# A change to a kernel

A Trainium2 kernel in Tile for eight cores. Each change is traced through the code before it is run; then its result is given, and at the end why.

## The inputs

From the reference program:

~~~python
D_MODEL = 1024
BATCH = 1
SEQ = 1024
DEPTH = 1
CHUNK = 64
LEFT_CHUNKS = 8
BAND = LEFT_CHUNKS + 1
N_MEM = 256
D_MIX = D_MODEL
ATT_HEADS = 8
ATT_HEAD_DIM = 64
D_ATT = ATT_HEADS * ATT_HEAD_DIM
CONV_GROUPS = 8
CONV_GROUP_DIM = 64
D_CONV = CONV_GROUPS * CONV_GROUP_DIM
CONV_W = 3
MAX_REL = 256
N_REL = 2 * MAX_REL + 1
D_IN_PROJ = 3 * D_ATT + 3 * D_CONV
X_HEADS = 4
X_HEAD_DIM = 128
D_X = X_HEADS * X_HEAD_DIM
N_EXPERTS = 32
TOP_K = 4
D_FF = D_MODEL
SWIGLU_LIMIT = 7.0
SWIGLU_ALPHA = 1.702
EXPERT_BLOCK = 128
EPS = 1e-6
NEG_INF = -1e30
kernel_name = "hybrid_chunk_attn_shortconv_memxattn_moe"
_drawn_inputs = setup_float32
def setup_float32(seed: int = 0) -> dict:
    key = jax.random.key(0)
    ks = jax.random.split(key, 26)
    f32 = jnp.float32
    def nrm(k, shape, scale):
        return jax.random.normal(k, shape, f32) * scale
    def gain(k, shape):
        return 1.0 + 0.1 * jax.random.normal(k, shape, f32)
    L = DEPTH
    return {
        "x": nrm(ks[0], (BATCH, SEQ, D_MODEL), 1.0),
        "mem": nrm(ks[1], (BATCH, N_MEM, D_MODEL), 1.0),
        "norm_mix_g": gain(ks[2], (L, D_MODEL)),
        "w_in": nrm(ks[3], (L, D_MODEL, D_IN_PROJ), D_MODEL ** -0.5),
        "q_norm_g": gain(ks[4], (L, ATT_HEAD_DIM)),
        "k_norm_g": gain(ks[5], (L, ATT_HEAD_DIM)),
        "rel_bias": nrm(ks[6], (L, ATT_HEADS, N_REL), 0.5),
        "conv_w": nrm(ks[7], (L, CONV_W, D_CONV), 0.5),
        "out_norm_a_g": gain(ks[8], (L, D_ATT)),
        "out_norm_b_g": gain(ks[9], (L, D_CONV)),
        "w_out": nrm(ks[10], (L, D_MIX, D_MODEL), D_MIX ** -0.5),
        "norm_xattn_g": gain(ks[11], (L, D_MODEL)),
        "norm_mem_g": gain(ks[12], (L, D_MODEL)),
        "w_xq": nrm(ks[13], (L, D_MODEL, D_X), D_MODEL ** -0.5),
        "w_xkv": nrm(ks[14], (L, D_MODEL, 2 * D_X), D_MODEL ** -0.5),
        "xq_norm_g": gain(ks[15], (L, X_HEAD_DIM)),
        "xk_norm_g": gain(ks[16], (L, X_HEAD_DIM)),
        "w_xo": nrm(ks[17], (L, D_X, D_MODEL), D_X ** -0.5),
        "norm_ffn_g": gain(ks[18], (L, D_MODEL)),
        "w_router": nrm(ks[19], (L, D_MODEL, N_EXPERTS), D_MODEL ** -0.5),
        "b_router": nrm(ks[20], (L, N_EXPERTS), 0.01),
        "w_gate_up": nrm(ks[21], (L, N_EXPERTS, D_MODEL, 2 * D_FF), D_MODEL ** -0.5),
        "b_gate_up": nrm(ks[22], (L, N_EXPERTS, 2 * D_FF), 0.02),
        "w_down": nrm(ks[23], (L, N_EXPERTS, D_FF, D_MODEL), D_FF ** -0.5),
        "b_down": nrm(ks[24], (L, N_EXPERTS, D_MODEL), 0.02),
    }
def setup_float32(seed=0):
    import zlib
    import numpy as np
    out = dict(_drawn_inputs(seed))
    spreads = {}
    factors = {'b_gate_up': 6.836, 'b_down': 7.877}
    for name, (base, spread) in spreads.items():
        noise = np.random.default_rng([zlib.crc32(name.encode()), seed]).standard_normal(out[name].shape)
        drawn = base * np.exp(spread * noise) if base else spread * noise
        out[name] = __import__('jax').numpy.asarray(drawn.astype(out[name].dtype))
    for name, factor in factors.items():
        out[name] = (out[name] * factor).astype(out[name].dtype)
    return out
def setup_inputs():
    return {k: jnp.asarray(v).astype(jnp.bfloat16) for k, v in setup_float32(0).items()}
~~~

## The kernel

This version passes the check below. Parts that the changes do not touch are left out, as marked.

~~~python
import concourse.bass as bass
from concourse import mybir
from concourse.libnrt import PhysicalAddress, logical_to_physical_core_id
from concourse.replica_groups import get_dma_mask_from_physical
BF = mybir.dt.bfloat16
F32 = mybir.dt.float32
H = mybir.dt.float16
I32 = mybir.dt.int32
U32 = mybir.dt.uint32
ALL = ("core_a", "core_b", "hbm")
A = mybir.AluOpType
AF = mybir.ActivationFunctionType
AX = mybir.AxisListType
GROUPS = [list(range(8))]
EPS = 1e-6
C = 256
NE = 4
def input_shard_spec():
    return {
        "x": (None, ALL, None),
        "rel_bias": (None, ALL, None),
        "conv_w": (None, None, ALL),
        "w_xkv": (None, None, ALL),
        "w_gate_up": (None, ALL, None, None),
        "b_gate_up": (None, ALL, None),
        "w_down": (None, ALL, None, None),
        "b_down": (None, ALL, None),
    }
def kernel(tc, ins, outs):
    nc = tc.nc
    V, S, PE, G = nc.vector, nc.scalar, nc.tensor, nc.gpsimd
# ... lines 32 to 37 left out
    dr = stack.enter_context(tc.tile_pool(name="dr", bufs=1, space=bass.MemoryType.DRAM))
    p1 = ExitStack()
    a = p1.enter_context(tc.sbuf_pool(name="a", bufs=1))
    b2 = p1.enter_context(tc.sbuf_pool(name="b2", bufs=2))
    ps = p1.enter_context(tc.psum_pool(name="ps", bufs=2))
    R2 = 10
    S.add_instruction(mybir.InstLoadActFuncSet(act_func_set_id=6, name=nc.get_next_instruction_name(), engine=mybir.EngineType.Activation))
    x_own = a.tile([128, 1024], BF, name="x_own")
    nc.sync.dma_start(out=x_own[:], in_=ins["x"][0])
    pid = nc.sync.partition_id()
    w_in_b = a.tile([128, 8, 384], BF, name="w_in_b", tag="w8")
# ... lines 49 to 52 left out
    gm_b = a.tile([128, 2, 8], BF, name="gm_b")
    for i, nm in enumerate(("norm_mix_g", "norm_mem_g")):
        nc.sync.dma_start(out=gm_b[:, i, :], in_=ins[nm][0].rearrange("(p k) -> p k", p=128))
    ones_f = top.tile([128, 128], F32, name="ones_f")
    V.memset(ones_f[:], 1.0)
    ident = top.tile([128, 128], BF, name="ident")
    ident_h = top.tile([128, 128], H, name="ident_h")
    G.affine_select(out=ident_h[:], in_=ones_f[:], pattern=[[-1, 128]], compare_op=A.is_equal, fill=0.0, base=0, channel_multiplier=1)
    G.tensor_copy(ident[:], ident_h[:])
    epst = top.tile([128, 1], F32, name="epst")
    V.memset(epst[:], EPS)
    def rstd(pool, src, scale, name, shape, eps=None, dt=F32, bufs=2):
        t = pool.tile(shape, F32, name=name + "_ln", tag="rs_ln" + str(shape), bufs=1)
        r = pool.tile(shape, dt, name=name + "_rs", tag="rs_rs" + str(shape) + str(dt), bufs=bufs)
        S.activation(t[:], src, AF.Ln, bias=(epst if eps is None else eps)[0:shape[0], :], scale=scale)
        S.activation(r[:], t[:], AF.Exp, scale=-0.5)
        return r
    def transpose_to(dst, src_t, evac, tag="tp"):
        tp = ps.tile([128, 8, 128], H, name="tp", tag="tp")
        for k in range(8):
            PE.transpose(tp[:, k, :], src_t[:, k::8], ident_h[:])
        evac(dst, tp)
    junk = a.tile([128, 1024], H, name="junk")
    hT2 = [a.tile([128, 8, 4, 128], H, name=f"hT{i}", tag=f"hTh{i}") for i in range(2)]
    hTo = b2.tile([128, 8, 128], H, name="hTo", tag="r2", bufs=R2)
    ss = a.tile([128, 2], F32, name="ss")
    S.activation(junk[:, 0:512], x_own[:, 0:512], AF.Square, accum_out=ss[:, 0:1])
    V.scalar_tensor_tensor(junk[:, 512:1024], x_own[:, 512:1024], 1.0, x_own[:, 512:1024], A.mult, A.mult, accum_out=ss[:, 1:2])
    ssum = a.tile([128, 1], F32, name="ssum")
    V.tensor_tensor(ssum[:], ss[:, 0:1], ss[:, 1:2], A.add)
    rx = rstd(b2, ssum[:], 1.0 / 1024, "rx", [128, 1])
    xn = b2.tile([128, 1024], H, name="xn", tag="r2", bufs=R2)
    V.tensor_scalar(xn[:], x_own[:], rx[:], None, A.mult)
    for i in range(2):
        tp = ps.tile([128, 8, 128], H, name="tp", tag="tp")
        for k in range(4):
            PE.transpose(tp[:, k, :], xn[:, 4 * i + k::8], ident_h[:])
        (V.tensor_copy if i == 0 else S.copy)(hTo[:, 4 * i:4 * i + 4, :], tp[:, 0:4, :])
    with tc.collective(replica_groups=GROUPS, shared_outs=[hT2[0][:], hT2[1][:]], sems=2) as cc:
        for i in range(2):
# ... lines 93 to 97 left out
    NOSYNC = mybir.DependencyInfo(mybir.DependencyClass.NoSync, mybir.DependencyReason.SCHED_ONLY)
    def later(i):
        tc.add_manual_dep(i.ins, trig.name, NOSYNC, reason="issue order")
    warm = ps.tile([128, 512], F32, name="warm", tag="mm")
    for _ in range(16):
        PE.matmul(warm[:], lhsT=ident_h[:], rhs=xn[:, 0:512], start=True, stop=True)
    anti = top.tile([128, 128], BF, name="anti")
    G.affine_select(out=anti[:], in_=ones_f[:], pattern=[[1, 128]], compare_op=A.is_equal, fill=0.0, base=-127, channel_multiplier=1)
    ustrict = top.tile([128, 128], BF, name="ustrict")
    G.affine_select(out=ustrict[:], in_=ones_f[:], pattern=[[1, 128]], compare_op=A.is_gt, fill=0.0, base=0, channel_multiplier=-1)
    ones_bf = top.tile([128, 128], BF, name="ones_bf")
    V.memset(ones_bf[:], 1.0)
    ones128 = top.tile([128, 128], BF, name="ones128")
    V.memset(ones128[:], 1.0 / 128)
    blk64 = top.tile([128, 128], BF, name="blk64")
# ... lines 113 to 115 left out
    blk512 = top.tile([128, 128], BF, name="blk512")
# ... lines 117 to 119 left out
    epsy = top.tile([128, 1], F32, name="epsy")
    V.memset(epsy[0:64, :], EPS)
    V.memset(epsy[64:128, :], EPS / 4096)
    iota_c = top.tile([128, C], F32, name="iota_c")
    G.iota(iota_c[:], [[1, C]], base=0, channel_multiplier=0, allow_small_or_imprecise_dtypes=True)
    iota_b = top.tile([128, C], BF, name="iota_b")
    G.tensor_copy(iota_b[:], iota_c[:])
    trash = top.tile([128, 2], F32, name="trash")
    G.iota(trash[:], [[128, 2]], base=1024, channel_multiplier=1, allow_small_or_imprecise_dtypes=True)
    info = top.tile([128, 8, NE, 5], BF, name="info")
# ... lines 130 to 132 left out
    scan01 = top.tile([128, NE, 8], F32, name="scan01")
    V.memset(scan01[:], 1.0)
    V.memset(scan01[:, :, 0:1], 0.0)
    def scale_rows(eng, dst, w, g, n):
        for k in range(n):
            eng.tensor_scalar(dst[:, k, :], w[:, k, :], g[:, k:k + 1], None, A.mult)
    ext = nc.dram_tensor("ext_bias", [768], BF)
# ... lines 140 to 143 left out
    for i in range(2):
        t = b2.tile([128, 1024], BF, name=f"mem{i}", tag="r2", bufs=R2)
# ... lines 146 to 148 left out
    w_xkv_b = b2.tile([128, 8, 128], BF, name="w_xkv_b", tag="r2", bufs=R2)
    later(G.memset(w_xkv_b[0:1, 0, 0:1], 0.0))
    nc.sync.dma_start(out=w_xkv_b[:], in_=ins["w_xkv"][0].rearrange("(p k) c -> p k c", p=128))
    par_b = a.tile([128, 24], BF, name="par_b")
    later(G.memset(par_b[:], 0.0))
# ... lines 154 to 161 left out
    bias = a.tile([128, 5, 128], BF, name="bias")
    later(G.memset(bias[0:1, :, 0:1], 0.0))
    nc.sync.dma_start(out=bias[:], in_=bass.AP(ext, 0, [[1, 128], [128, 5], [1, 128]]))
    par = a.tile([128, 24], F32, name="par")
    g_x, g_o, gqk, gxf, cw = par[:, 0:8], par[:, 8:16], par[:, 16:17], par[:, 17:19], par[:, 19:22]
    bguf = top.tile([128, NE, 16], F32, name="bguf")
    def after(dst, src):
        G.tensor_copy(dst, src)
    w_xq_b = a.tile([128, 8, 512], BF, name="w_xq_b", tag="w8")
    wo = ins["w_out"][0].rearrange("(h r p) n -> h p r n", h=2, p=64)
    w_xo = a.tile([128, 4, 1024], BF, name="w_xo", tag="w8b")
    x3 = top.tile([128, 1024], F32, name="x3")
    h3 = top.tile([128, 1024], H, name="h3")
    bdn = top.tile([128, NE, 8], BF, name="bdn")
    NQ = 4
    CW = 1024 // NQ
    zbufs = [dr.tile([1280, CW], BF, name=f"zbuf{i}") for i in range(NQ)]
    hbuf = dr.tile([1024, 1024], H, name="hbuf")
    zero = a.tile([128, 512], BF, name="zero")
    later(G.memset(zero[:], 0.0))
    wgu_t, wdn_t = [None] * NE, [None] * NE
    def after_act(dst, src):
        S.copy(dst, src)
    def load_gu(e, pool, tag, gate=None, after=after, dyn=None, n=8):
        wg = wgu_t[e] if n < 0 else pool.tile([128, 8, 2048], BF, name=f"wgu{e}", tag=tag)
        ks = range(n) if n > 0 else range(8 + n, 8)
        if gate is not None:
            for k in ks:
                after(wg[0:1, k, 0:1], gate)
        if dyn is None:
            src = ins["w_gate_up"][0, e].rearrange("(p k) n -> p k n", p=128)
        else:
            src = ins["w_gate_up"][0, bass.ds(dyn, 1)].rearrange("o (p k) n -> p (o k) n", p=128)
        for k in ks:
            nc.sync.dma_start(out=wg[:, k, :], in_=src[:, k, :])
        wgu_t[e] = wg
        return wg
    def load_dn(e, pool, tag, gate=None, after=after, dyn=None, n=4):
        wd = wdn_t[e] if n < 0 else pool.tile([128, 8, 1024], BF, name=f"wdn{e}", tag=tag)
        ks = range(0, 2 * n, 2) if n > 0 else range(8 + 2 * n, 8, 2)
        if gate is not None:
            for k in ks:
                after(wd[0:1, k, 0:1], gate)
        if dyn is None:
            src = ins["w_down"][0, e].rearrange("(p k) n -> p k n", p=128)
        else:
            src = ins["w_down"][0, bass.ds(dyn, 1)].rearrange("o (p k) n -> p (o k) n", p=128)
        for k in ks:
            nc.sync.dma_start(out=wd[:, k:k + 2, :], in_=src[:, k:k + 2, :])
        wdn_t[e] = wd
        return wd
    gz = a.tile([128, 1], F32, name="gz")
    V.tensor_scalar(gz[:], hTo[:, 7, 0:1], 0.0, None, A.mult)
    gm = a.tile([128, 2, 8], F32, name="gm")
    V.tensor_scalar(gm[:].rearrange("p i k -> p (i k)"), gm_b[:].rearrange("p i k -> p (i k)"), gz[:], None, A.add)
    g_mix, g_mem = gm[:, 0, :], gm[:, 1, :]
    w_in = a.tile([128, 8, 384], H, name="w_in", tag="w6")
    w_xkv = a.tile([128, 8, 128], H, name="w_xkv")
    scale_rows(V, w_in, w_in_b, g_mix, 8)
    mss = a.tile([128, 2], F32, name="mss")
# ... lines 222 to 226 left out
    g_ffn = a.tile([128, 1024], BF, name="g_ffn")
    later(G.memset(g_ffn[0:1, 0:1], 0.0))
    g_xb = a.tile([128, 1024], BF, name="g_xb")
    later(G.memset(g_xb[0:1, 0:1], 0.0))
    nc.sync.dma_start(out=g_xb[:], in_=bass.AP(ins["norm_xattn_g"], 0, [[0, 128], [1, 1024]]))
    nc.sync.dma_start(out=g_ffn[:], in_=bass.AP(ins["norm_ffn_g"], 0, [[0, 128], [1, 1024]]))
    w_r = a.tile([128, 8, 32], BF, name="w_r")
    later(G.memset(w_r[0:1, 0, 0:1], 0.0))
    nc.sync.dma_start(out=w_r[:], in_=ins["w_router"][0].rearrange("(p k) c -> p k c", p=128))
    b_r = a.tile([128, 32], BF, name="b_r")
    later(G.memset(b_r[0:1, 0:1], 0.0))
    nc.sync.dma_start(out=b_r[:], in_=bass.AP(ins["b_router"], 0, [[0, 128], [1, 32]]))
    G.dma_start(out=bguf[:], in_=ins["b_gate_up"][0].rearrange("e (p c) -> p e c", p=128))
    gk = a.tile([128, 1], F32, name="gk")
    V.tensor_scalar(gk[:], hT2[1][:, 0, 0, 0:1], 0.0, None, A.mult)
    qn = b2.tile([128, 1024], H, name="qn", tag="r2", bufs=R2)
    kn = b2.tile([128, 1024], H, name="kn", tag="r2", bufs=R2)
    vcg = b2.tile([128, 1024], H, name="vcg", tag="r2", bufs=R2)
    bgs = b2.tile([128, 1024], H, name="bgs", tag="r2", bufs=R2)
    u = a.tile([128, 1026], H, name="u")
    cdiag = a.tile([128, 3, 128], H, name="cdiag")
    vtok = b2.tile([128, 8, 128], H, name="vtok", tag="r2", bufs=R2)
    yT = a.tile([128, 1024], H, name="yT")
    AB = [ps.tile([128, 2, 512], F32, name="AB", tag="big") for _ in range(2)]
    Cc = [ps.tile([128, 512], F32, name="Cc", tag="mm") for _ in range(2)]
    def proj(kh, hf, ms=(2, 0, 1)):
        for m in ms:
            dst = {0: AB[hf][:, 0, :], 1: AB[hf][:, 1, :], 2: Cc[hf][:]}[m]
            for k in range(4):
                PE.matmul(dst, lhsT=w_in[:, 4 * kh + k, m * 128:(m + 1) * 128], rhs=hT2[kh][:, 4 * hf:4 * hf + 4, k, :], start=kh == 0 and k == 0, stop=kh == 1 and k == 3, skip_group_check=True)
    HF = [slice(hf * 512, hf * 512 + 512) for hf in range(2)]
    hi = slice(64, 128)
    msqs, rs, hms, sps, pts, pTs, yps = {}, {}, [], {}, {}, {}, {}
    def square(hf):
        sq = b2.tile([128, 512], BF, name="sq", tag="sq")
        S.activation(sq[:], AB[hf][:, 0, :], AF.Square)
        msqs[hf] = sq
    def meansq_r(hf):
        rs[hf] = rstd(b2, rs[hf][:], 1.0, "rqk", [128, 512], bufs=1)
    def meansq(hf, r=True):
        msq = ps.tile([128, 512], F32, name="msq", tag="tp")
        PE.matmul(msq[:], lhsT=blk64[:], rhs=msqs[hf][:], start=True, stop=True)
        rs[hf] = msq
        if r:
            meansq_r(hf)
    def evac_b(hf):
        S.copy(bgs[hi, HF[hf]], Cc[hf][0:64, :])
    def evac_v(hf):
        V.tensor_copy(vcg[:, HF[hf]], AB[hf][:, 1, :])
    def evac_u(hf):
        V.scalar_tensor_tensor(u[hi, 2 + hf * 512:514 + hf * 512], Cc[hf][hi, :], 1.0 / 64, vcg[hi, HF[hf]], A.mult, A.mult)
    def evac_qk(hf):
        V.scalar_tensor_tensor(qn[0:64, HF[hf]], AB[hf][0:64, 0, :], gqk[0:64, :], rs[hf][0:64, :], A.mult, A.mult)
        V.scalar_tensor_tensor(kn[0:64, HF[hf]], AB[hf][hi, 0, :], gqk[hi, :], rs[hf][hi, :], A.mult, A.mult)
    def vtr(hf):
        tp = ps.tile([128, 8, 128], H, name="tpv", tag="tp")
        for i in range(4):
            tb = 4 * hf + i
            PE.transpose(tp[:, i, :], vcg[:, tb * 128:(tb + 1) * 128], ident_h[:])
        V.tensor_copy(vtok[:, 4 * hf:4 * hf + 4, 0:64], tp[:, 0:4, 0:64])
    def mem_sq(i):
        S.activation(junk[:], ms_t[i][:], AF.Square, bias=gz[:], accum_out=mss[:, i:i + 1])
    def mem_norm():
        mrs = rstd(b2, mss[:], 1.0 / 1024, "rm", [128, 2])
        for i in range(2):
            hm = b2.tile([128, 1024], H, name="hm", tag="r2", bufs=R2)
            V.tensor_scalar(hm[:], ms_t[i][:], mrs[:, i:i + 1], None, A.mult)
            hms.append(hm)
    def nkj(b):
        nk = min(b, 4) + 1
        return nk, 5 - nk
    def scores(b):
        nk, j0 = nkj(b)
        if b == 1:
            sp = (sps["t"], 512)
        else:
            t = ps.tile([128, 512], F32, name="sp2", tag="tp") if b == 2 else ps.tile([128, 1024], F32, name="sp", tag="big")
            sps["t"] = t
            sp = (t, 0)
        t, o = sp
        sps[b] = sp
        q_b = qn[:, b * 128:(b + 1) * 128]
        at = lambda j, n=1: t[:, o + (j - j0) * 128:o + (j - j0 + n) * 128]
        for j in range(j0, 5):
            first = (j - j0) % 4 == 0
            PE.matmul(at(j), lhsT=bias[:, 4 - j, :], rhs=anti[:], start=first, stop=False, skip_group_check=True)
        kb = (b - nk + 1) * 128
        n1 = min(nk, 4)
        PE.matmul(at(j0, n1), lhsT=q_b, rhs=kn[:, kb:kb + n1 * 128], start=False, stop=True, skip_group_check=True)
        if nk == 5:
            PE.matmul(at(4), lhsT=q_b, rhs=kn[:, b * 128:(b + 1) * 128], start=False, stop=True, skip_group_check=True)
    def soft(b):
        nk, j0 = nkj(b)
        t, o = sps[b]
        src = t[:, o:o + nk * 128]
        negm = b2.tile([128, 1], F32, name="negm", tag="negm", bufs=3)
        V.tensor_reduce(negm[:], src, AX.X, A.max, negate=True)
        pt = b2.tile([128, 640], H, name="pt", tag="pt", bufs=3)
        S.activation(pt[:, 0:nk * 128], src, AF.Exp, bias=negm[:])
        pts[b] = pt
    def ptr(b):
        nk, j0 = nkj(b)
        tp = ps.tile([128, 1024], H, name="tpp", tag="tp")
        for j in range(nk):
            PE.transpose(tp[:, j * 128:(j + 1) * 128], pts[b][:, j * 128:(j + 1) * 128], ident_h[:])
        pT = b2.tile([128, 640], H, name="pT", tag="pT")
        V.tensor_copy(pT[:, 0:nk * 128], tp[:, 0:nk * 128])
        pTs[b] = pT
    def pv(b):
        nk, j0 = nkj(b)
        yp = ps.tile([128, 128], F32, name="yp", tag="mm")
        for j in range(nk):
            PE.matmul(yp[:], lhsT=vtok[:, b - nk + 1 + j, :], rhs=pTs[b][:, j * 128:(j + 1) * 128], start=j == 0, stop=j == nk - 1)
        yps[b] = yp
    def fin_l(b):
        ld = b2.tile([64, 128], F32, name="ld", tag="ld")
        S.activation(ld[:], yps[b][hi, :], AF.Ln)
        S.activation(ld[:], ld[:], AF.Exp, scale=-1.0)
        sps[b] = ld
    def fin(b):
        V.tensor_tensor(yT[0:64, b * 128:(b + 1) * 128], yps[b][0:64, :], sps[b][:], A.mult)
    def conv(hf):
        cvp = ps.tile([128, 512], F32, name="cvp", tag="tp")
        for w in range(3):
            PE.matmul(cvp[:], lhsT=cdiag[:, w, :], rhs=u[:, hf * 512 + w:hf * 512 + w + 512], start=w == 0, stop=w == 2)
        V.tensor_tensor(yT[hi, HF[hf]], cvp[hi, :], bgs[hi, HF[hf]], A.mult)
    hmT = [b2.tile([128, 8, 128], H, name=f"hmT{i}", tag="r2", bufs=R2) for i in range(2)]
    kvm = a.tile([128, 256], H, name="kvm")
    def mem_tr(i, hf):
        tp = ps.tile([128, 8, 128], H, name="tph", tag="tp")
        for k in range(4):
            PE.transpose(tp[:, k, :], hms[i][:, 4 * hf + k::8], ident_h[:])
        S.copy(hmT[i][:, 4 * hf:4 * hf + 4, :], tp[:, 0:4, :])
    def mem_kv(i):
        kvp = ps.tile([128, 128], F32, name="kvp", tag="mm")
        for k in range(8):
            PE.matmul(kvp[:], lhsT=w_xkv[:, k, :], rhs=hmT[i][:, k, :], start=k == 0, stop=k == 7)
        S.copy(kvm[:, i * 128:(i + 1) * 128], kvp[:])
    att = ExitStack()
    att.enter_context(tc.manual_schedule(engines={PE.engine, V.engine, S.engine}))
    V.memset(qn[64:128, :], 0.0)
    V.memset(kn[64:128, :], 0.0)
    V.memset(u[0:64, :], 0.0)
    V.memset(u[64:128, 0:2], 0.0)
    V.memset(vtok[:, :, 64:128], 1.0)
    proj(0, 0)
    proj(1, 0)
    mem_sq(0)
    evac_b(0)
    square(0)
    proj(0, 1, (2,))
    meansq(0)
    evac_v(0)
    V.tensor_scalar(par[:], par_b[:], gk[:], None, A.add)
    V.tensor_scalar(gqk[0:64, :], gqk[0:64, :], 0.125, None, A.mult)
    evac_u(0)
    mem_sq(1)
    proj(0, 1, (0, 1))
    evac_qk(0)
    V.memset(bias[0:64, 0, 0:64], -1e30)
    V.memset(bias[64:128, 4, 64:128], -1e30)
    proj(1, 1)
    mem_norm()
    evac_b(1)
    square(1)
    vtr(0)
    scores(0)
    scores(1)
    meansq(1, False)
    soft(0)
    meansq_r(1)
    evac_v(1)
    soft(1)
    ptr(0)
    evac_u(1)
    ptr(1)
    evac_qk(1)
    pv(0)
    scores(2)
    pv(1)
    fin_l(0)
    soft(2)
    fin(0)
    scores(3)
    vtr(1)
    for w in range(3):
        G.tensor_scalar(cdiag[:, w, :], ident_h[:], cw[:, w:w + 1], None, A.mult)
    G.tensor_tensor(w_xkv[:], w_xkv_b[:], g_mem.unsqueeze(2).to_broadcast([128, 8, 128]), A.mult)
    w_out = []
    for n in range(2):
        t = a.tile([128, 8, 512], BF, name=f"w_out{n}", tag=f"hTh{n}")
        after(t[0:1, 0, 0:1], w_xq_b[0:1, 0, 0:1])
        after(t[64:65, 0, 0:1], w_xq_b[64:65, 0, 0:1])
        for q in range(2):
            nc.sync.dma_start(out=t[64 * q:64 * q + 64, :, :], in_=wo[q][:, :, n * 512:(n + 1) * 512])
        w_out.append(t)
    for b in range(3, 8):
        fin_l(b - 2)
        soft(b)
        ptr(b - 1)
        fin(b - 2)
        if b < 7:
            scores(b + 1)
        pv(b - 1)
        if b == 4 or b == 5:
            conv(b - 4)
        if b < 7:
            mem_tr((b - 3) // 2, (b - 3) % 2)
        if b == 5:
            mem_kv(0)
        if b == 7:
            mem_kv(1)
        if b == 7:
            kva = a.tile([128, 8, 256], H, name="kva")
            with tc.collective(replica_groups=GROUPS, shared_outs=[kva[:]], sems=1) as cc:
                inc = cc.remote_dma_broadcast_einops(kva[:], kvm[:], remote_sem=cc.sems[0], repeat="R p f -> S p R f")
                cc.wait_inc(cc.sems[0], inc, acquire=[kva[:]])
            load_gu(0, wpool, "wguA", w_out[1][0:1, 0, 0:1])
    ptr(7)
    fin_l(6)
    fin(6)
    pv(7)
    fin_l(7)
    fin(7)
    att.close()
    gx = a.tile([128, 1], F32, name="gx")
    V.tensor_scalar(gx[:], gxf[:, 0:1], gxf[:, 1:2], 128.0 ** -0.5, A.mult, A.mult)
    knx = a.tile([128, 4, 256], H, name="knx")
    vx = a.tile([128, 8, 128], H, name="vx")
    def memory_keys():
        ksq = b2.tile([128, 4, 256], BF, name="ksq", tag="r2", bufs=R2)
        S.activation(ksq[:], kva[:, 0:4, :], AF.Square)
        for i in range(2):
            kms = ps.tile([128, 512], F32, name="kms", tag="mm")
            PE.matmul(kms[:], lhsT=ones128[:], rhs=ksq[:, 2 * i:2 * i + 2, :], start=True, stop=True)
            r = rstd(b2, kms[:], 1.0, "rk", [128, 512], bufs=1)
            V.tensor_tensor(knx[:, 2 * i:2 * i + 2, :].rearrange("p h m -> p (h m)"), kva[:, 2 * i:2 * i + 2, :].rearrange("p h m -> p (h m)"), r[:], A.mult)
        tp = ps.tile([128, 8, 128], H, name="tpx", tag="tp")
        for hh in range(4):
            for i in range(2):
                PE.transpose(tp[:, hh * 2 + i, :], kva[:, 4 + hh, i * 128:(i + 1) * 128], ident_h[:])
        V.tensor_copy(vx[:], tp[:])
        return ksq[:, 2:4, :]
    Y = a.tile([128, 8, 128], H, name="Y")
    with tc.collective(replica_groups=GROUPS, shared_outs=[Y[:]], sems=1) as cc:
        inc = cc.remote_dma_broadcast_einops(Y[:], yT[:].rearrange("p (s t) -> p s t", s=8), remote_sem=cc.sems[0], rearrange="R p S t -> S p R t")
        cc.wait_inc(cc.sems[0], inc, acquire=[Y[:]])
    warm = ps.tile([128, 2, 512], F32, name="warm2", tag="big")
    def keep_warm(rhs, n):
        for _ in range(n):
            PE.matmul(warm[:, 0, :], lhsT=(ident if rhs.dtype == BF else ident_h)[:], rhs=rhs, start=True, stop=True)
    keep_warm(memory_keys(), 9)
    ysq = b2.tile([128, 8, 128], BF, name="ysq", tag="r2", bufs=R2)
    V.tensor_tensor(ysq[:, 0:4, :], Y[:, 0:4, :], Y[:, 0:4, :], A.mult)
    S.activation(ysq[:, 4:8, :], Y[:, 4:8, :], AF.Square)
    gateY = Y[0:1, 0, 0:1]
    load_gu(1, wpool, "wguB", gateY)
# ... lines 484 to 488 left out
    for i in range(NQ):
        nc.sync.dma_start(out=zbufs[i][:].rearrange("(k p) n -> p k n", p=128), in_=zero[:, 0:CW].unsqueeze(1).to_broadcast([128, 10, CW]))
    yms = ps.tile([128, 128], F32, name="yms", tag="mm")
    for rr in range(8):
        PE.matmul(yms[:], lhsT=blk512[:], rhs=ysq[:, rr, :], start=rr == 0, stop=rr == 7)
    ry = rstd(b2, yms[:], 1.0, "ry", [128, 128], epsy, dt=F32)
    Yn = b2.tile([128, 8, 128], H, name="Yn", tag="r2", bufs=R2)
    mix = ps.tile([128, 2, 512], F32, name="mix", tag="big")
# ... lines 497 to 503 left out
    x2 = b2.tile([128, 1024], F32, name="x2", tag="r4", bufs=1)
    xg32 = b2.tile([128, 1024], F32, name="xg32", tag="xg32", bufs=1)
    def norm_rows(res, nm, gain, dst, copy):
        s1 = b2.tile([128, 2], F32, name=nm + "s2", tag="nrs2")
        for n in range(2):
            h = slice(n * 512, (n + 1) * 512)
            S.activation(junk[:, h], res[:, n, :], AF.Square, accum_out=s1[:, n:n + 1])
            V.tensor_tensor(xg32[:, h], res[:, n, :], gain[:, h], A.mult)
        st = b2.tile([128, 1], F32, name=nm + "s", tag="nrs")
        V.tensor_scalar(st[:], s1[:, 0:1], 1.0 / 1024, EPS, A.mult, A.add)
        r = rstd(b2, s1[:, 1:2], 1.0 / 1024, nm, [128, 1], st)
        V.tensor_scalar(dst[:, 0:512], xg32[:, 0:512], r[:], None, A.mult)
        S.activation(dst[:, 512:1024], xg32[:, 512:1024], AF.Copy, scale=r[:])
        V.tensor_copy(copy[:].rearrange("p (n d) -> p n d", n=2), res[:])
    h2 = b2.tile([128, 1024], H, name="h2", tag="r2", bufs=R2)
    norm_rows(mix, "r2", g_xb, h2, x2)
    h2T = b2.tile([128, 8, 128], H, name="h2T", tag="r2", bufs=R2)
    def split_copy(d, t):
        V.tensor_copy(d[:, 0:4, :], t[:, 0:4, :])
        S.copy(d[:, 4:8, :], t[:, 4:8, :])
    transpose_to(h2T, h2, split_copy)
    xqp = ps.tile([128, 512], F32, name="xqp", tag="mm")
# ... lines 526 to 528 left out
    x2p = a.tile([128, 2, 1024], BF, name="x2p", tag="w6")
    G.tensor_copy(x2p[:, 0, :], x2[:])
    G.tensor_tensor(x2p[:, 1, :], x2[:], x2p[:, 0, :], A.subtract)
    qsq = a.tile([128, 4], F32, name="qsq")
    qx = a.tile([128, 4, 128], H, name="qx")
# ... lines 534 to 536 left out
    for hh in range(4):
        S.activation(junk[:, hh * 128:(hh + 1) * 128], xqp[:, hh * 128:(hh + 1) * 128], AF.Square, accum_out=qsq[:, hh:hh + 1])
    rq = rstd(b2, qsq[:], 1.0 / 128, "rq", [128, 4])
    tp = ps.tile([128, 8, 128], H, name="tpq", tag="tp")
    for hh in range(4):
        PE.transpose(tp[:, hh, :], qx[:, hh, :], ident_h[:])
    qxT = a.tile([128, 4, 128], H, name="qxT")
    V.tensor_scalar(qxT[:], tp[:, 0:4, :], gx[:], None, A.mult)
    sx = ps.tile([128, 4, 256], F32, name="sx", tag="big")
    px = b2.tile([128, 4, 256], H, name="px", tag="r2", bufs=R2)
    mx = a.tile([128, 4], F32, name="mx")
    dx = a.tile([128, 4], F32, name="dx")
    rdx = a.tile([128, 4], F32, name="rdx")
    tp = ps.tile([128, 8, 128], H, name="tpm", tag="tp")
    pxT = b2.tile([128, 8, 128], H, name="pxT", tag="r2", bufs=R2)
    ox = ps.tile([128, 4, 128], F32, name="ox", tag="mm")
    oxT = a.tile([128, 4, 128], H, name="oxT")
# ... lines 554 to 556 left out
    for hh in range(4):
        V.tensor_reduce(mx[:, hh:hh + 1], sx[:, hh, :], AX.X, A.max, negate=True)
        V.tensor_tensor(mx[:, hh:hh + 1], mx[:, hh:hh + 1], rq[:, hh:hh + 1], A.mult)
        S.activation(px[:, hh, :], sx[:, hh, :], AF.Exp, bias=mx[:, hh:hh + 1], scale=rq[:, hh:hh + 1], accum_out=dx[:, hh:hh + 1])
    for hh in range(4):
        V.reciprocal(rdx[:, hh:hh + 1], dx[:, hh:hh + 1])
        V.tensor_scalar(px[:, hh, :], px[:, hh, :], rdx[:, hh:hh + 1], None, A.mult)
        for i in range(2):
            PE.transpose(tp[:, hh * 2 + i, :], px[:, hh, i * 128:(i + 1) * 128], ident_h[:])
        (V.tensor_copy if hh % 2 == 0 else S.copy)(pxT[:, 2 * hh:2 * hh + 2, :], tp[:, 2 * hh:2 * hh + 2, :])
    for hh in range(4):
        for i in range(2):
            PE.matmul(ox[:, hh, :], lhsT=vx[:, hh * 2 + i, :], rhs=pxT[:, hh * 2 + i, :], start=i == 0, stop=i == 1)
        (V.tensor_copy if hh % 2 == 1 else S.copy)(oxT[:, hh, :], ox[:, hh, :])
    xo = ps.tile([128, 2, 512], F32, name="xo", tag="big")
    for n in range(2):
# ... lines 573 to 577 left out
    gates = top.tile([128, 8, NE], F32, name="gates")
    gall = top.tile([128, 8, NE], F32, name="gall")
    with tc.collective(replica_groups=GROUPS, shared_outs=[hbuf[:], gall[:]], sems=2) as cc:
        inc = cc.remote_dma_broadcast_einops(hbuf[:], h3[:], remote_sem=cc.sems[0], repeat="R p f -> S (R p) f")
        cc.wait_inc(cc.sems[0], inc, acquire=[hbuf[:]])
        h3T = b2.tile([128, 8, 128], H, name="h3T", tag="r2", bufs=R2)
        transpose_to(h3T, h3, split_copy)
        lgp = ps.tile([128, 32], F32, name="lgp", tag="mm")
        for k in range(8):
            PE.matmul(lgp[:], lhsT=h3T[:, k, :], rhs=w_r[:, k, :], start=k == 0, stop=k == 7)
        lg = a.tile([128, 32], F32, name="lg")
        V.tensor_tensor(lg[:], lgp[:], b_r[:], A.add)
        t8 = a.tile([128, 8], F32, name="t8")
        V.max(t8[:], lg[:])
        nm8 = a.tile([128, 1], F32, name="nm8")
        V.tensor_scalar(nm8[:], t8[:, 0:1], -1.0, None, A.mult)
        ex = a.tile([128, 32], F32, name="ex")
        S.activation(ex[:], lg[:], AF.Exp, bias=nm8[:])
        gmr = a.tile([128, 32], F32, name="gmr")
        gs = a.tile([128, 1], F32, name="gs")
        V.scalar_tensor_tensor(gmr[:], lg[:], t8[:, 3:4], ex[:], A.is_ge, A.mult, accum_out=gs[:])
        V.reciprocal(gs[:], gs[:])
        V.tensor_scalar(gates[:].rearrange("p s e -> p (s e)"), gmr[:], gs[:], None, A.mult)
        inc = cc.remote_dma_broadcast_einops(gall[:], gates[:], remote_sem=cc.sems[1], rearrange="R p S e -> S p R e")
        cc.wait_inc(cc.sems[1], inc, acquire=[gall[:]])
    gsent = top.tile([128, 1], F32, name="gsent")
# ... lines 604 to 610 left out
    for i in range(2):
        for lst, nm in ((gT, "gt"), (sT, "st"), (lT, "lt")):
            t = m1.tile([128, C], BF, name=f"{nm}{i}")
            G.memset(t[:], 0.0)
            lst.append(t)
        t = m1.tile([128, 8, C], BF, name=f"yTe{i}")
# ... lines 617 to 619 left out
    NB = C // 128
# ... lines 621 to 623 left out
    bdnf = m1.tile([128, NE, 8], F32, name="bdnf")
    V.tensor_copy(bdnf[:], bdn[:])
    V.tensor_scalar(bguf[:, :, 1::2], bguf[:, :, 1::2], 1.0, None, A.add)
    msk = m1.tile([128, 8, NE], BF, name="msk")
    V.tensor_scalar(msk[:], gall[:], 0.0, None, A.is_gt)
    mflat = msk[:].rearrange("p r e -> p (r e)")
    rt = psr.tile([128, 512], F32, name="rt")
# ... lines 631 to 634 left out
    tot = m1.tile([128, NE, 8], F32, name="tot")
    V.tensor_copy(tot[:], totp.rearrange("p r e -> p e r"))
    incl = m1.tile([128, NE, 8], F32, name="incl")
    V.tensor_tensor_scan(incl[:].rearrange("p e r -> p (e r)"), scan01[:].rearrange("p e r -> p (e r)"), tot[:].rearrange("p e r -> p (e r)"), 0.0, A.mult, A.add)
    pcnt = m1.tile([1, 1], I32, name="pcnt")
    pmax = m1.tile([1, 1], F32, name="pmax")
# ... lines 641 to 645 left out
    base = m1.tile([128, NE, 8], F32, name="base")
# ... lines 647 to 652 left out
    ghi = m1.tile([128, 8, NE], F32, name="ghi")
    V.tensor_copy(ghi[:], info[:, :, :, 3])
    V.tensor_tensor(info[:, :, :, 4], gall[:], ghi[:], A.subtract)
    def slot_tables(e, pool, idp, sfx="", pos=pos):
        oh = ohp.tile([128, 8, C], BF, name="oh", tag="oh")
# ... lines 658 to 662 left out
        idf5 = pool.tile([128, NB, 5], F32, name="idf5", tag="idf5")
        V.tensor_copy(idf5[:].rearrange("p b c -> p (b c)"), idp)
        tok = pool.tile([128, NB], F32, name="tok", tag="tok")
        V.tensor_tensor(tok[:], idf5[:, :, 0], idf5[:, :, 1], A.add)
        idg = pool.tile([128, NB], U32, name="idg", tag=f"idg{e}{sfx}")
        V.tensor_copy(idg[:], tok[:])
        inv = pool.tile([128, NB], F32, name="inv", tag="inv")
# ... lines 670 to 672 left out
        ids = pool.tile([128, NB], U32, name="ids", tag=f"ids{e}{sfx}")
        V.tensor_copy(ids[:], inv[:])
        gsl = pool.tile([128, NB], F32, name="gsl", tag=f"gsl{e}{sfx}")
# ... lines 676 to 678 left out
    def gather(idg, bk, pool, bufs=4, tag="xg"):
        xg = pool.tile([128, 1024], H, name="xg", tag=tag, bufs=bufs)
        gathered.append(G.indirect_dma_start(out=xg[:], out_offset=None, in_=hbuf[:], in_offset=bass.IndirectOffsetOnAxis(ap=idg[:, bk:bk + 1], axis=0)))
        return xg
    def behind_gather(dst, src):
        cp = G.tensor_copy(dst, src)
        tc.add_manual_dep(cp.ins, gathered[-1].ins.name, NOSYNC, reason="issue order")
    def load_x(xg_l, psm, behind=None):
        xgT = m2.tile([128, 8, C], BF, name="xgT", tag="xgT")
        for bk in range(NB):
            xg = xg_l[bk]
            tp = psm.tile([128, 8, 128], H, name="tpe", tag="tp")
            for k in range(8):
                t = PE.transpose(tp[:, k, :], xg[:, k::8], ident_h[:])
                if behind is not None and k == 0:
                    tc.add_manual_dep(t.ins, behind[0].ins.name, NOSYNC, reason="issue order")
            (V.tensor_copy if bk % 2 == 1 and behind is None else S.copy)(xgT[:, :, bk * 128:(bk + 1) * 128], tp[:])
        return xgT
    def gate_up(e, j, wg, xgT, actT, psm, dyn=True):
        gl = psm.tile([128, 2, C], F32, name="gl", tag="gl", bufs=3)
        p = (lambda ap: ap.shape_from_register(rP[e])) if dyn else (lambda ap: ap)
        v = (lambda ap: ap.shape_from_register(rV[e])) if dyn else (lambda ap: ap)
        sc = (lambda ap: ap.shape_from_register(rS[e])) if dyn else (lambda ap: ap)
        for half in range(2):
            for k in range(8):
                lhsT = wg[:, k, 2 * j + half::16] if dyn else wg[:, k, :].rearrange("p (c s) -> p c s", s=16)[:, :, bass.ds(j * 2 + half, 1)].rearrange("p c s -> p (c s)")
                mm = PE.matmul(p(gl[:, half, :]), lhsT=lhsT, rhs=p(xgT[:, k, :]), start=k == 0, stop=k == 7)
        i = j % 2 if dyn else 0
        gt, st, lt = gT[i], sT[i], lT[i]
        bg, bl = [bguf[:, e, 2 * j + h:2 * j + h + 1] if dyn else bguf[:, e, bass.ds(j * 2 + h, 1)] for h in range(2)]
        act = actT[:, j, :] if dyn else actT[:, bass.ds(j, 1), :].rearrange("p j c -> p (j c)")
        V.tensor_scalar(v(gt[:]), v(gl[:, 0, :]), bg, 7.0, A.add, A.min)
        S.activation(sc(st[:]), sc(gt[:]), AF.Silu, scale=1.702)
        V.tensor_scalar(v(lt[:]), v(gl[:, 1, :]), bl, 8.0, A.add, A.min)
        return mm, V.scalar_tensor_tensor(act, lt[:], -6.0, st[:], A.max, A.mult)
    def down(e, m, wd, actT, yt, psm, dyn=True):
        yp = psm.tile([128, C], F32, name="ype", tag="ype")
        p = (lambda ap: ap.shape_from_register(rP[e])) if dyn else (lambda ap: ap)
        v = (lambda ap: ap.shape_from_register(rV[e])) if dyn else (lambda ap: ap)
        for j in range(8):
            lhsT = wd[:, j, m * 128:(m + 1) * 128] if dyn else wd[:, j, bass.ds(m * 128, 128)]
            PE.matmul(p(yp[:]), lhsT=lhsT, rhs=p(actT[:, j, :]), start=j == 0, stop=j == 7)
        y, bd = (yt[:, m, :], bdnf[:, e, m:m + 1]) if dyn else (yt[:, bass.ds(m, 1), :].rearrange("p m c -> p (m c)"), bdnf[:, e, bass.ds(m, 1)])
        V.tensor_scalar(v(y), v(yp[:]), 1.0 / 1.702, bd, A.mult, A.add)
    NM = 8 // NQ
    SYNC = mybir.DependencyInfo(mybir.DependencyClass.Sync, mybir.DependencyReason.DATA)
    writes = [[] for _ in range(NQ)]
    def rows():
        return m2.tile([128, 1024], BF, name="yr", tag="yr", bufs=3)
    def put(tab, yt, qs, psm, free=True, yrs=None):
        idg, ids, gsl = tab
        new = {q: [] for q in qs}
        for bk in range(NB):
            tp = psm.tile([128, 8, 128], BF, name="tpy", tag="tp")
            yr = rows() if yrs is None else yrs[bk]
            m0, m1_ = qs[0] * NM, (qs[-1] + 1) * NM
            for m in range(m0, m1_):
                PE.transpose(tp[:, m, :], yt[:, m, bk * 128:(bk + 1) * 128], ident[:])
            S.activation(yr[:, m0 * 128:m1_ * 128], tp[:, m0:m1_, :].rearrange("p m d -> p (m d)"), AF.Copy, scale=gsl[:, bk:bk + 1])
            for q in qs:
                w = G.indirect_dma_start(out=zbufs[q][:], out_offset=bass.IndirectOffsetOnAxis(ap=ids[:, bk:bk + 1], axis=0), in_=yr[:, q * CW:(q + 1) * CW], in_offset=None, compute_op=A.add, bounds_check=1279, oob_is_err=True)
                if not free:
                    continue
                for p_ in writes[q]:
                    tc.add_manual_dep(w.ins, p_.name, SYNC, reason="adds of an earlier expert to these rows")
# ... lines 744 to 753 left out
    def load_regs(e, engs, src=None):
        cn = cnt[0:1, e:e + 1]
        if src is not None:
            cnl = m1.tile([1, 1], I32, name="cnl")
            V.tensor_scalar(c3[:, 1:2], src, 0.0, None, A.mult)
            V.tensor_tensor(cnl[:], cn, c3[:, 1:2], A.add)
            cn = cnl[:]
# ... lines 761 to 770 left out
    if True:
        if True:
# ... lines 773 to 775 left out
            with none.Else():
                posx = m1.tile([128, NE, 8], F32, name="posx")
                V.tensor_copy(posx[:], pos[:])
                rot = m1.tile([128, 16], F32, name="rot")
                def rotate(parts):
                    n = parts[0].shape[1:]
                    tv = rot[:, 0:n[0]]
                    V.tensor_copy(tv, parts[0])
                    for i in range(NE - 1):
                        V.tensor_copy(parts[i], parts[i + 1])
                    V.tensor_copy(parts[NE - 1], tv)
                with tc.For_i(0, npass):
                    V.tensor_scalar(posx[:], posx[:], float(-C), None, A.add)
                    with tc.For_i(0, NE) as ex_i:
# ... lines 790 to 793 left out
                        actT = m2.tile([128, 8, C], BF, name="actT", tag="actT")
# ... lines 795 to 809 left out
    wm = psm.tile([128, 512], F32, name="wm", tag="ype")
    def keep_busy(n, cols):
        for _ in range(n):
            PE.matmul(wm[:, 0:cols], lhsT=ident_h[:], rhs=h3[:, 0:cols], start=True, stop=True)
    c3 = m1.tile([1, 2], F32, name="c3")
    V.tensor_scalar(c3[:, 0:1], tabs[0][2][0:1, 0:1], 0.0, 3.0, A.mult, A.add)
    cnt = m1.tile([1, NE], I32, name="cnt")
# ... lines 817 to 829 left out
    for e in range(NE):
        actT = m2.tile([128, 8, C], BF, name="actT", tag="actT")
# ... lines 832 to 854 left out
    zr = wpool.tile([128, 2, NQ, 8, CW], BF, name="zr", tag="wguB")
    zin, rall = [zr[:, 0, q] for q in range(NQ)], [zr[:, 1, q] for q in range(NQ)]
    e = NE - 1
    res = m1.tile([128, 1024], BF, name="res")
    yrs = [rows() for _ in range(NB)]
    with tc.collective(replica_groups=GROUPS, shared_outs=[*zin, *rall], sems=2 * NQ + 2) as cc:
        for q in range(NQ):
# ... lines 862 to 866 left out
            inc = cc.remote_dma_broadcast_einops(zin[q], zbufs[q][0:1024, :], remote_sem=cc.sems[q], rearrange="R (S p) f -> S p R f", sizes={"S": 8}, local_sem=cc.sems[2 * NQ + 1])
            for trig in list(nc.cur_bb.bb.instructions)[n0:]:
                for p_ in writes[q]:
                    tc.add_manual_dep(trig, p_.name, SYNC, reason="every block of the last expert")
            cc.wait_inc(cc.sems[q], inc, acquire=[zin[q]])
        for q in range(NQ):
            cols = slice(q * CW, (q + 1) * CW)
            fp = psm.tile([128, CW], F32, name="fp", tag="ype")
# ... lines 875 to 877 left out
        for arm in tc.SwitchCoreId([mybir.EngineType.Pool, mybir.EngineType.SP], n=128):
# ... lines 879 to 881 left out
            for q in range(NQ):
                cols = slice(q * CW, (q + 1) * CW)
                if rank != 0:
                    to = PhysicalAddress.from_phys(phys[0], node_id=arm.node_id_4)
                    cc.remote_dma(rall[q][:, rank, :], res[:, cols], remote_sem=cc.sems[NQ + q], pid=to.pnc, routing_id=to.rid, dma_engine_mask=masks[rank], local_sem=cc.sems[2 * NQ])
                else:
                    nc.sync.dma_start(out=out[0][0:128, cols], in_=res[:, cols])
                    cc.wait_inc(cc.sems[NQ + q], sum(m.bit_count() for m in masks[1:]), acquire=[rall[q]])
# ... lines 890 to 895 left out
~~~

## The check

Each version is built for the chip and then run in the instruction-level simulator with its race detector on. The run must end, and the outputs must be finite and agree with the reference within bounds. A version can fail by a data race, a semaphore race, a deadlock, NaN or inf, wrong values, a read of memory that it has not written, or a refusal by the build. The simulator fills memory that was never written with NaN and refuses most reads of bytes that still belong to an earlier tile. Tile gives a tile its slot at its first write; tiles of one tag take their slots in the order in which the code first writes them, while other ready work may be reordered; a deadlock over slots is found when the kernel is built.

## Change 1, to the kernel above

~~~diff
--- before.py
+++ after.py
@@ -261,14 +261,19 @@
         sq = b2.tile([128, 512], BF, name="sq", tag="sq")
         S.activation(sq[:], AB[hf][:, 0, :], AF.Square)
         msqs[hf] = sq
-    def meansq_r(hf):
-        rs[hf] = rstd(b2, rs[hf][:], 1.0, "rqk", [128, 512], bufs=1)
+    def meansq_l(hf):
+        msq = rs[hf]
+        rs[hf] = b2.tile([128, 512], F32, name="rqk", tag="rs_rs[128, 512]dt.float32", bufs=1)
+        S.activation(rs[hf][:], msq[:], AF.Ln, bias=epst[:])
+    def meansq_e(hf):
+        S.activation(rs[hf][:], rs[hf][:], AF.Exp, scale=-0.5)
     def meansq(hf, r=True):
         msq = ps.tile([128, 512], F32, name="msq", tag="tp")
         PE.matmul(msq[:], lhsT=blk64[:], rhs=msqs[hf][:], start=True, stop=True)
         rs[hf] = msq
         if r:
-            meansq_r(hf)
+            meansq_l(hf)
+            meansq_e(hf)
     def evac_b(hf):
         S.copy(bgs[hi, HF[hf]], Cc[hf][0:64, :])
     def evac_v(hf):
@@ -299,8 +304,11 @@
         nk, j0 = nkj(b)
         if b == 1:
             sp = (sps["t"], 512)
+            sps["t01"] = sps["t"]
+        elif b == 3:
+            sp = (sps["t01"], 0)
         else:
-            t = ps.tile([128, 512], F32, name="sp2", tag="tp") if b == 2 else ps.tile([128, 1024], F32, name="sp", tag="big")
+            t = ps.tile([128, 512], F32, name="sp2", tag="mm") if b == 2 else ps.tile([128, 1024], F32, name="sp", tag="big")
             sps["t"] = t
             sp = (t, 0)
         t, o = sp
@@ -315,12 +323,18 @@
         PE.matmul(at(j0, n1), lhsT=q_b, rhs=kn[:, kb:kb + n1 * 128], start=False, stop=True, skip_group_check=True)
         if nk == 5:
             PE.matmul(at(4), lhsT=q_b, rhs=kn[:, b * 128:(b + 1) * 128], start=False, stop=True, skip_group_check=True)
-    def soft(b):
+    def red(b):
         nk, j0 = nkj(b)
         t, o = sps[b]
         src = t[:, o:o + nk * 128]
         negm = b2.tile([128, 1], F32, name="negm", tag="negm", bufs=3)
         V.tensor_reduce(negm[:], src, AX.X, A.max, negate=True)
+        pts[b] = negm
+    def ex(b):
+        nk, j0 = nkj(b)
+        t, o = sps[b]
+        src = t[:, o:o + nk * 128]
+        negm = pts[b]
         pt = b2.tile([128, 640], H, name="pt", tag="pt", bufs=3)
         S.activation(pt[:, 0:nk * 128], src, AF.Exp, bias=negm[:])
         pts[b] = pt
@@ -329,6 +343,10 @@
         tp = ps.tile([128, 1024], H, name="tpp", tag="tp")
         for j in range(nk):
             PE.transpose(tp[:, j * 128:(j + 1) * 128], pts[b][:, j * 128:(j + 1) * 128], ident_h[:])
+        pTs[b] = tp
+    def evac_p(b):
+        nk, j0 = nkj(b)
+        tp = pTs[b]
         pT = b2.tile([128, 640], H, name="pT", tag="pT")
         V.tensor_copy(pT[:, 0:nk * 128], tp[:, 0:nk * 128])
         pTs[b] = pT
@@ -345,11 +363,14 @@
         sps[b] = ld
     def fin(b):
         V.tensor_tensor(yT[0:64, b * 128:(b + 1) * 128], yps[b][0:64, :], sps[b][:], A.mult)
-    def conv(hf):
+    cvs = {}
+    def conv_mm(hf):
         cvp = ps.tile([128, 512], F32, name="cvp", tag="tp")
         for w in range(3):
             PE.matmul(cvp[:], lhsT=cdiag[:, w, :], rhs=u[:, hf * 512 + w:hf * 512 + w + 512], start=w == 0, stop=w == 2)
-        V.tensor_tensor(yT[hi, HF[hf]], cvp[hi, :], bgs[hi, HF[hf]], A.mult)
+        cvs[hf] = cvp
+    def conv_ev(hf):
+        V.tensor_tensor(yT[hi, HF[hf]], cvs[hf][hi, :], bgs[hi, HF[hf]], A.mult)
     hmT = [b2.tile([128, 8, 128], H, name=f"hmT{i}", tag="r2", bufs=R2) for i in range(2)]
     kvm = a.tile([128, 256], H, name="kvm")
     def mem_tr(i, hf):
@@ -385,6 +406,9 @@
     evac_qk(0)
     V.memset(bias[0:64, 0, 0:64], -1e30)
     V.memset(bias[64:128, 4, 64:128], -1e30)
+    for w in range(3):
+        G.tensor_scalar(cdiag[:, w, :], ident_h[:], cw[:, w:w + 1], None, A.mult)
+    G.tensor_tensor(w_xkv[:], w_xkv_b[:], g_mem.unsqueeze(2).to_broadcast([128, 8, 128]), A.mult)
     proj(1, 1)
     mem_norm()
     evac_b(1)
@@ -393,25 +417,40 @@
     scores(0)
     scores(1)
     meansq(1, False)
-    soft(0)
-    meansq_r(1)
+    scores(2)
+    red(0)
+    ex(0)
     evac_v(1)
-    soft(1)
+    red(1)
+    ex(1)
+    evac_u(1)
     ptr(0)
-    evac_u(1)
+    scores(3)
+    meansq_l(1)
+    red(2)
+    ex(2)
+    meansq_e(1)
+    evac_p(0)
     ptr(1)
+    red(3)
+    ex(3)
+    evac_p(1)
+    pv(0)
+    ptr(2)
+    fin_l(0)
     evac_qk(1)
-    pv(0)
-    scores(2)
     pv(1)
-    fin_l(0)
-    soft(2)
+    evac_p(2)
+    ptr(3)
     fin(0)
-    scores(3)
+    fin_l(1)
+    fin(1)
+    pv(2)
+    evac_p(3)
+    scores(4)
     vtr(1)
-    for w in range(3):
-        G.tensor_scalar(cdiag[:, w, :], ident_h[:], cw[:, w:w + 1], None, A.mult)
-    G.tensor_tensor(w_xkv[:], w_xkv_b[:], g_mem.unsqueeze(2).to_broadcast([128, 8, 128]), A.mult)
+    pv(3)
+    conv_mm(0)
     w_out = []
     for n in range(2):
         t = a.tile([128, 8, 512], BF, name=f"w_out{n}", tag=f"hTh{n}")
@@ -420,23 +459,30 @@
         for q in range(2):
             nc.sync.dma_start(out=t[64 * q:64 * q + 64, :, :], in_=wo[q][:, :, n * 512:(n + 1) * 512])
         w_out.append(t)
-    for b in range(3, 8):
+    for b in range(4, 8):
         fin_l(b - 2)
-        soft(b)
-        ptr(b - 1)
+        red(b)
+        ex(b)
+        if b > 4:
+            ptr(b - 1)
+            evac_p(b - 1)
         fin(b - 2)
         if b < 7:
             scores(b + 1)
-        pv(b - 1)
-        if b == 4 or b == 5:
-            conv(b - 4)
-        if b < 7:
-            mem_tr((b - 3) // 2, (b - 3) % 2)
+        if b > 4:
+            pv(b - 1)
+        if b == 4:
+            conv_ev(0)
+            mem_tr(0, 0)
+            mem_tr(0, 1)
         if b == 5:
+            mem_tr(1, 0)
+            mem_tr(1, 1)
             mem_kv(0)
-        if b == 7:
+            conv_mm(1)
+        if b == 6:
+            conv_ev(1)
             mem_kv(1)
-        if b == 7:
             kva = a.tile([128, 8, 256], H, name="kva")
             with tc.collective(replica_groups=GROUPS, shared_outs=[kva[:]], sems=1) as cc:
                 inc = cc.remote_dma_broadcast_einops(kva[:], kvm[:], remote_sem=cc.sems[0], repeat="R p f -> S p R f")
@@ -444,6 +490,7 @@
             load_gu(0, wpool, "wguA", w_out[1][0:1, 0, 0:1])
     ptr(7)
     fin_l(6)
+    evac_p(7)
     fin(6)
     pv(7)
     fin_l(7)
~~~

### Trace

1. The diff, hunk by hunk.
- `meansq_r` becomes `meansq_l` (Ln from PSUM into the `rqk` tile, tag `rs_rs[128, 512]dt.float32`, bufs=1) and `meansq_e` (Exp in place).
- `scores`: block 2 moves from tag "tp" to "mm"; block 3 reuses the tile of blocks 0 and 1 at column 0, through `sps["t01"]`.
- `soft` splits into `red` (V, negm) and `ex` (S, pt); `pts[b]` holds negm, then pt.
- `ptr` loses its evacuation to `evac_p`; `pTs[b]` holds the PSUM tile, then pT.
- `conv` splits into `conv_mm` and `conv_ev`, with `cvs` between.
- `cdiag` and `w_xkv` on Pool move ahead of `proj(1, 1)`.
- The prologue interleaves blocks 0 to 3, and `pv(3)` and `conv_mm(0)` precede the loop.
- The loop runs 4..7; `mem_tr`, `mem_kv`, the kva collective and `load_gu(0)` move to b = 4, 5, 6.
- `evac_p(7)` joins the tail.

2. Slots under `manual_schedule`: PE, V and S issue as written, so a tile whose slot is released only by a later line could deadlock, and would if that line is on the same engine. Pool `ps` has two slots per tag: "tp" 2 x 2 KiB, "big" 2 x 4 KiB, "mm" 2 x 2 KiB, which is 16 KiB, all eight banks. No tag is added.

3. Tag "mm". The order is warm, Cc0, Cc1, sp2, yp0, yp1, yp2, yp3, yp4, kvp0, yp5, kvp1, yp6, yp7.
- sp2 needs Cc0 free: its readers `evac_b(0)` and `evac_u(0)` precede `scores(2)`.
- yp0 needs Cc1: `evac_b(1)` and `evac_u(1)` precede `pv(0)`.
- yp1 needs sp2: `red(2)` and `ex(2)` precede `pv(1)`.
- yp2 needs yp0: `fin(0)` precedes `pv(2)`. yp3 needs yp1: `fin(1)` also precedes `pv(2)`.
- b=5: `fin(2)` ran at b=4, so yp4 has a slot; `fin(3)` precedes `mem_kv(0)`, so kvp0 has one.
- b=6: kvp0 was copied out at once, so yp5 fits; `fin(4)` frees yp4 for kvp1. b=7: `fin(5)` comes before `pv(6)`; kvp1 is also free.
- Tail: `fin(6)` comes before `pv(7)`.
No cycle here.

4. Tag "tp": msq0, tpv0, msq1, tpp0, tpp1, tpp2, tpp3, tpv1, cvp0, tph, tph, tpp4, tph, tph, cvp1, tpp5, tpp6, tpp7.
- msq1 needs msq0, read by the Ln in `meansq(0)`. tpp0 takes tpv0's slot, copied inside `vtr(0)`.
- Is tpp1 stuck behind msq1? `meansq_l(1)` reads msq1 before `ptr(1)`, and `evac_p(0)` also precedes it, so it is not.
- tpp2 needs tpp0 (`evac_p(0)`); tpp3 needs tpp1 (`evac_p(1)` is before `pv(0)`); tpv1 needs tpp2; cvp0 needs tpp3, emptied by `evac_p(3)`.
- cvp0 stays live until `conv_ev(0)` at b=4, which precedes both `mem_tr` calls.
- cvp1, opened at b=5, crosses into b=6. There `ptr(5)` takes the slot of the last tph, already copied by S; `conv_ev(1)` follows, before `ptr(6)` at b=7.

5. Tag "big": AB0, AB1, sp01, sp4, sp5, sp6, sp7. sp01 takes AB0, whose last reader is `evac_qk(0)`. sp4 and sp5 take the slots of AB1 and sp01, last read by `evac_qk(1)` and `ex(3)`, which precede `scores(4)`. sp6 at b=5 needs sp4, read by `ex(4)`; sp7 at b=6 needs sp5, read by `ex(5)`. All are earlier lines.

6. Does `scores(3)` destroy live scores in sp01? Block 3 has nk=4, j0=1, o=0, so columns 0..511: exactly bank 0. Block 0 sat at columns 0..127 of that bank; `ex(0)` precedes `scores(3)` in the code and Tile tracks the write after read. Block 1 sits at 512..767, in bank 1, and is untouched. The name is right: `scores(1)` sets `sps["t01"]` before `scores(2)` replaces `sps["t"]`.

7. Accumulation bits. For b=3, `first` is true only at j=1; the Trainium skill's PSUM page states that such a matmul clears the bits of the whole 2 KiB bank over the written quadrants, all four here. Blocks j=2,3,4 then overwrite and the 512-column QK matmul adds. For b=2, j0=2: start at j=2, 384 columns, then QK adds over the same 384. Block 1's bits in bank 1 lie outside that zero region. The sums are correct.

8. Could PE write bank 0 for block 3 while V or S reads bank 1 for block 1? Different banks do not collide by that page, and Tile orders same-bank pairs. Then `red(3)` waits for the matmuls by data.

9. Inputs of the early blocks. Block 3 uses qn columns 384..511 and kn 0..511, all from `evac_qk(0)`. Block 4 uses qn and kn 512..639, from `evac_qk(1)`, issued before `scores(4)`. `evac_qk(1)` itself follows `meansq_e(1)`. `pv(3)` reads vtok blocks 0..3 from `vtr(0)` and the ones from the memset; `pv(4)` needs block 4 from `vtr(1)`, before the loop.

10. The norm: `rstd` with scale 1.0 is Ln(msq+eps), then Exp(-0.5 t). The new pair computes the same, in place on fp32, with `epst[:]` over 128 partitions. The bufs=1 slot: the second `rqk` needs the first's readers, `evac_qk(0)`, done earlier. If the written tag spelled differently from `str(dt)`, it would only add one 2 KiB slot; the space total cannot be formed.

11. SBUF rings. pt (3): pt3 needs pt0, read by `ptr(0)` before `ex(3)`; pt4 needs pt1, pt5 needs pt2, both read in the prologue. pT (2): `evac_p(2)` needs pT0, read by `pv(0)`; `evac_p(3)` needs pT1, read by `pv(1)`; `evac_p(4)` needs pT2, read by `pv(2)`. negm is consumed directly. ld (2): ld2 needs ld0, used by `fin(0)`. All precede.

12. Dictionary hand-offs: each `ex(b)` follows `red(b)`, each `ptr(b)` follows `ex(b)`, each `pv(b)` follows `evac_p(b)`, block 7 included. `fin` covers 0, 1, then 2..5 in the loop, then 6 and 7. The later `ex = a.tile(...)` rebinds the function's name, but the last call of `ex(b)` is at b=7, before it.

13. Pool moves. `cdiag` reads `cw`, a slice of `par`, written by the V line after `evac_v(0)`; `w_xkv` reads `g_mem`, written much earlier, and `w_xkv_b`. Both writers precede in code. Operands are SBUF, legal for GpSimd. Neither waits for later PE, V or S work.

14. Convolution: `conv_mm(0)` reads u columns 0..513: memset 0..1 and `evac_u(0)` 2..513. `conv_mm(1)` reads 512..1025, completed by `evac_u(1)`. Both halves of yT partitions 64..127 are written by `conv_ev(0)` and `conv_ev(1)`.

15. Memory path: hmT0 is complete at b=4, `mem_kv(0)` at b=5; hmT1 complete at b=5, `mem_kv(1)` at b=6, before the broadcast of `kvm` in that same branch. Tag r2 keeps its order hm, hm, hmT0, hmT1, ksq. `load_gu(0)` stays in the branch, so it runs once, and `w_out[1]` exists before the loop.

16. Weighing: no slot wait points at a later line, no value is read before its writer, and PSUM sharing is bank-separated. The riskiest new access is `scores(3)` into the tile still holding block 1; it closes at `sp = (sps["t01"], 0)` with four blocks of 128 columns ending at 512, after `ex(0)`. The remaining doubt is builder behaviour under the manual schedule. The forecast is a pass.

Verdict before the run: it passes the check (chance of passing: 88 in 100).

### Result

The version passed the check.

## Why change 1 passed

A near version read memory that it had not written, or went out of bounds:

~~~text
concourse.bass_interp.WorkerFailure: Worker process crashed during simulation: 1 (exit code 1), 2 (exit code 1), 3 (exit code 1), 4 (exit code 1), 5 (exit code 1), 6 (exit code 1), 7 (exit code 1), 8 (exit code 1)
Worker 1 raised RuntimeError: Attempt to read data for sbuf tensor cdiag_294 (id: 62) accessed memory that's uninitialized
(The other workers' errors are in this exception's `raised`, and on stderr.)
~~~

From that version to this one:

~~~diff
--- before.py
+++ after.py
@@ -407,4 +407,7 @@
     V.memset(bias[0:64, 0, 0:64], -1e30)
     V.memset(bias[64:128, 4, 64:128], -1e30)
+    for w in range(3):
+        G.tensor_scalar(cdiag[:, w, :], ident_h[:], cw[:, w:w + 1], None, A.mult)
+    G.tensor_tensor(w_xkv[:], w_xkv_b[:], g_mem.unsqueeze(2).to_broadcast([128, 8, 128]), A.mult)
     proj(1, 1)
     mem_norm()
@@ -449,7 +452,4 @@
     pv(3)
     conv_mm(0)
-    for w in range(3):
-        G.tensor_scalar(cdiag[:, w, :], ident_h[:], cw[:, w:w + 1], None, A.mult)
-    G.tensor_tensor(w_xkv[:], w_xkv_b[:], g_mem.unsqueeze(2).to_broadcast([128, 8, 128]), A.mult)
     w_out = []
     for n in range(2):
~~~

The place most easily broken is `conv_mm(0)`, hoisted to just after `pv(3)`. Its matmul takes `lhsT=cdiag[:, w, :]` for w = 0, 1, 2. In the passing kernel the three `G.tensor_scalar(cdiag[:, w, :], ...)` writes stood before the loop, whose first `conv` call came at b == 4, so position protected the read.

The near version kept those writes below the hoisted `conv_mm(0)`. Tile derives read-after-write order from the access history in the order in which the code issues instructions, so the earlier read found no writer to wait for. The message agrees: "sbuf tensor cdiag_294 (id: 62) accessed memory that's uninitialized". It names the tensor, not the reader; the reader is the matmul in `conv_mm(0)`, because every line between the `cdiag` tile call and its writes is printed and no other line there reads it.

This version issues the three writes before `proj(1, 1)`, after `V.tensor_scalar(par[:], par_b[:], gk[:], None, A.add)` has filled `cw`. The read now has a producer. The `w_xkv` product moves along with them; its first reader, `mem_kv(0)` at b == 5, came after it in both versions.

The deciding rule, that a read waits only for writers traced before it, comes from how Tile tracks accesses; the message fits it.

On a chip. No chip run of this version is shown, and a pass in the simulator leaves that open.

The trace in hindsight. The forecast was right, but the deciding check is incomplete. Step 13 traced the inputs of the moved Pool writes ("Both writers precede in code"), yet no step said that `cdiag` is written before `conv_mm(0)`. Step 14 listed only `u` as that matmul's input, and step 16 named `scores(3)` as the riskiest access. The general claim "no value is read before its writer" holds here, without that pair traced.

Step 10 left the spelling of `str(dt)` open, and the result does not settle it, since either spelling could pass. The pass settles the slot order under the manual schedule, at the build, and the reuse of bank 0 by block 3 for the simulator only.

To carry over. When a consumer is hoisted in a Tile kernel, list every operand of it, constant weights included, and check that each one's writing line still stands above its new place.
